# A change to a kernel

A Trainium2 kernel in raw Bass. Each change is traced through the code before it is run; then its result is given, and at the end why.

## The inputs

From the reference program:

~~~python
D_MODEL = 1024
BATCH = 1
SEQ = 512
DEPTH = 1
CHUNK = 64
Q_BLOCK = 128
HEAD_DIM = 64
H_FOX = 8
H_CHK = 8
W_FOX = H_FOX * HEAD_DIM
W_CHK = H_CHK * HEAD_DIM
LEFT_CHUNKS = 8
MAX_REL = 128
N_REL = 2 * MAX_REL + 1
N_BRANCH = 2
D_FF = 4 * D_MODEL
EPS = 1e-6
NEG = -1e30
N_IN = 3 * W_FOX + H_FOX + 3 * W_CHK + N_BRANCH * D_MODEL
SPLITS = tuple(np.cumsum([W_FOX, W_FOX, W_FOX, H_FOX, W_CHK, W_CHK, W_CHK]).tolist())
DEPTH_2 = 2
N_EVEN = (DEPTH_2 + 1) // 2
N_ODD = DEPTH_2 // 2
DN_ALPHA = (2.0 * DEPTH_2) ** 0.25
DN_BETA = (8.0 * DEPTH_2) ** -0.25
LN_EPS = 1e-5
RMS_EPS = 1e-6
GLA_HEADS = 4
GLA_DK = 64
GLA_DV = 128
GLA_GATE_RANK = 16
GLA_TAU = 16.0
GLA_QK = GLA_HEADS * GLA_DK
GLA_V = GLA_HEADS * GLA_DV
GLA_SPLITS = (GLA_QK, GLA_QK, GLA_V, GLA_V, GLA_GATE_RANK)
GLA_IN = sum(GLA_SPLITS)
GLA_OFFSETS = tuple(int(o) for o in np.cumsum(GLA_SPLITS)[:-1])
RW_HEADS = 8
RW_N = 64
RW_W = RW_HEADS * RW_N
RW_DECAY_RANK = 64
RW_A_RANK = 64
RW_GATE_RANK = 160
def setup_inputs(seed=0):
    out = dict(first_inputs(seed))
    for name, value in second_inputs(seed + 1).items():
        if name != "x":
            out[name + "_2"] = value
    return out
def setup_inputs(seed=0):
    import zlib
    import numpy as np
    out = dict(_drawn_inputs(seed))
    spreads = {}
    factors = {'norm1': 7.732,
     'norm2': 3.188,
     'gla_gate_b_2': 7.721,
     'gla_norm_g_2': 8.0,
     'rwkv_w2_2': 2.979,
     'rwkv_a0_2': 8.0,
     'rwkv_k_k_2': 8.0,
     'rwkv_k_a_2': 8.0,
     'rwkv_r_k_2': 3.261,
     'rwkv_ln_g_2': 8.0,
     'rwkv_ln_b_2': 8.0,
     'mla_q_norm_g_2': 8.0,
     'mla_w_q_b_2': 3.131,
     'mla_kv_norm_g_2': 8.0}
    for name, (base, spread) in spreads.items():
        noise = np.random.default_rng([zlib.crc32(name.encode()), seed]).standard_normal(out[name].shape)
        drawn = base * np.exp(spread * noise) if base else spread * noise
        out[name] = __import__('jax').numpy.asarray(drawn.astype(out[name].dtype))
    for name, factor in factors.items():
        out[name] = (out[name] * factor).astype(out[name].dtype)
    return out
~~~

## The kernel

This version passes the check below. Parts that the changes do not touch are left out, as marked.

~~~python
import math
from contextlib import ExitStack
import numpy as np
import concourse.bass as bass
from concourse import mybir
F32 = mybir.dt.float32
F32R = mybir.dt.float32r
BF16 = mybir.dt.bfloat16
I32 = mybir.dt.int32
ACT = mybir.ActivationFunctionType
ALU = mybir.AluOpType
AX = mybir.AxisListType
# ... lines 13 to 16 left out
NT = T // P
# ... lines 18 to 22 left out
RNCH = T // RC
# ... lines 24 to 37 left out
    def __init__(self, eng, signal, before=0):
        self.eng, self.counter, self.before, self.n = eng, signal, before, 0
# ... lines 40 to 43 left out
class Core:
# ... lines 45 to 55 left out
    def sig(self, name):
        if name not in self.counters:
            self.counters[name] = Signal(self.ctx.enter_context(self.nc.semaphore(name)))
        return self.counters[name]
    def ended(self, **counts):
        for name, n in counts.items():
# ... lines 62 to 71 left out
def constants(core, A):
    nc, ctx = core.nc, core.ctx
    core.x = core.sb(ctx, "x", [P, KD, T])
    core.ident = core.sb(ctx, "ident", [P, P])
    core.ones = core.sb(ctx, "ones", [P, 32])
    core.mean_ones = core.sb(ctx, "mean_ones", [P, P])
    core.head_ones = core.sb(ctx, "head_ones", [P, P])
    core.centre = core.sb(ctx, "centre", [P, P])
    core.head_ident = core.sb(ctx, "head_ident", [P, HD])
    core.chunk_mask = core.sb(ctx, "chunk_mask", [P, P], BF16)
    core.tri = core.sb(ctx, "tri", [P, 2, P])
    core.in_chunk = core.sb(ctx, "in_chunk", [P, CPT, HD])
    core.scan_keep = core.sb(ctx, "scan_keep", [P, T])
    core.pick_pair_head = core.sb(ctx, "pick_pair_head", [P, 4, P])
    core.of_own_half = core.sb(ctx, "of_own_half", [P, HD])
# ... lines 87 to 97 left out
    places, at = [], 0
    for name, src in vectors:
# ... lines 100 to 102 left out
        places.append((name, src, at, n))
        at += n
    core.places, core.row_tiles = places, -(-at // P)
    core.vec = core.sb(ctx, "vec", [P, core.row_tiles * P])
    core.v = {name: core.vec[:, at:at + n] for name, _, at, n in places}
# ... lines 108 to 143 left out
    core.AH = core.sb(ctx, "act_hi", [P, KD, T], F32R)
    core.AL = core.sb(ctx, "act_lo", [P, KD, T], F32R)
class Span:
    def __init__(self, signal, n):
        self.sem, self.before = signal.sem, signal.base
        signal.base += n
    def at(self, n):
        return self.sem, n + self.before
# ... lines 152 to 165 left out
        self.pair, self.which = pair, which
# ... lines 167 to 195 left out
        load.before, self.users[room] = self.users.get(room), load
# ... lines 197 to 321 left out
EDGE = 4
# ... lines 323 to 328 left out
class Gemm:
    BANKS, FEW = 6, 2
    def __init__(self, core, ctx, jobs, norms=(), first_parts=9, slots=5, few_banks=None, bank=None, given=0, few_first=None,
                 pair=None, ahead=None, home=None):
        self.core, self.ctx, self.weights, self.jobs, self.early = core, ctx, core.weights, jobs, first_parts
# ... lines 334 to 346 left out
        while n < len(tiles):
            behind = next((name for name in norms if starts[name] == n + EDGE), None)
            ahead = next((name for name in norms if starts[name] == n), None)
            if behind or ahead:
                self.edges[behind or ahead, "tail" if behind else "head"] = len(self.subs)
                for h in range(2):
                    for i in range(EDGE):
                        group = 1 if behind else (EDGE, 2)[h] if i == 0 else 0 if i < (EDGE, 2)[h] else 1
# ... lines 355 to 363 left out
        few, before = False, {}
# ... lines 365 to 594 left out
    def __init__(self, core, g, jobs, norm, high_at, low_at, sums_at, made_at, extra, extra_free, splits, free=None,
                 high_free=None):
        self.core, self.g, self.w, self.norm, self.splits, self.free = core, g, core.weights, norm, splits, free
# ... lines 598 to 618 left out
        core, half, w = self.core, T // 2, self.w
# ... lines 620 to 639 left out
        before = None
# ... lines 641 to 724 left out
        for k, after in enumerate(self.splits):
# ... lines 726 to 764 left out
        for k, after in enumerate(self.splits):
# ... lines 766 to 826 left out
class Shift(Hook):
# ... lines 828 to 833 left out
    def vector_after(self, e, n):
        if n == self.behind:
# ... lines 836 to 843 left out
    def __init__(self, core, alpha=1.0, x_ready=always):
# ... lines 845 to 875 left out
class SevenRelu(ReluSquared):
    DVE_STEPS, DVE_TAKES = (0, 0), (0, 1)
    def __init__(self, core, tiles, *places):
        super().__init__(*places)
# ... lines 880 to 993 left out
    def __init__(self, core, src, high, low, after=(-1,) * KD):
        self.src, self.high, self.low, self.after = src, high, low, after
# ... lines 996 to 998 left out
        for k, after in enumerate(self.after):
# ... lines 1000 to 1002 left out
        for k, after in enumerate(self.after):
# ... lines 1004 to 1013 left out
        self.tile, self.func, self.after = tile, func, after
        self.done = Span(core.sig("through"), len(after))
    def scalar_after(self, e, n):
        for k, after in enumerate(self.after):
# ... lines 1018 to 1023 left out
        self.k, self.cols, self.h, self.after, self.before = k, cols, h, after, before
class Norm(Hook):
    RING, LATE_SQUARES, POOL_LOWS = T * 4, False, (1, 3, 5)
    def __init__(self, core, src, n, squares, high=None, low=None, in_place=True, g=None, b=None, eps=0.0, features=D,
                 spans=HALVES, level=(-1, -1), root=(0, 0), scale=(-1, -1), ready=None, readers=(), lane=0, free=None, free_bank=None):
        self.core, self.src, self.n, self.high, self.low, self.in_place = core, src, n, high, low, in_place
# ... lines 1030 to 1047 left out
        place = 0
        for i, q in enumerate(squares):
            q.n, width = i, q.cols.stop - q.cols.start
            place = -(-place // width) * width
            q.at = place % self.RING
            place += width
# ... lines 1054 to 1188 left out
class LayerNorm(Norm):
    LATE_SQUARES, POOL_LOWS = True, (1, 3)
    def __init__(self, core, mean=(0, 0), centre=(-1, -1), **kinds):
# ... lines 1192 to 1197 left out
    def gpsimd(self, e):
# ... lines 1199 to 1205 left out
        for h, span in enumerate(HALVES):
            for i in range(EDGE - 1):
                e.wait_ge(*self.ready(EDGE + i, h))
                e.wait_ge(*self.totalled.at(EDGE - 1 + h * (EDGE - 1) + i))
                e.tensor_tensor(total[:, span], total[:, span], self.src(EDGE + i)[:, span], ALU.add)\
# ... lines 1211 to 1236 left out
    def tensor(self, e, a, b):
        for h, span in enumerate(HALVES):
            if a <= self.mean_before[h] < b:
                out = self.core.stat_bank[h][:, 0:T // 2]
                e.wait_ge(*self.totalled.at(self.totals[h]))
                e.matmul(out, self.core.mean_ones[:, :], self.core.norm_total[:, span], start=True, stop=False)
                e.wait_ge(*self.ready(self.n - 1, h))
                e.matmul(out, self.core.mean_ones[:, :], self.src(self.n - 1)[:, span], start=False, stop=True)\
# ... lines 1245 to 1258 left out
def norm_space(core, ctx, layer_norms=True, at=None, bank=None):
# ... lines 1260 to 1265 left out
    core.norm_squares = buffer("norm_squares", [P, Norm.RING])
    core.norm_stat = buffer("norm_stat", [P, 2, 3, P])
    if layer_norms:
        core.norm_total = buffer("norm_total", [P, T])
    else:
        core.norm_y = buffer("norm_y", [P, 4, T // 2])
    core.stat_bank = bank or [core.ps(ctx, f"norm_bank{n}", [P, T]) for n in range(2)]
# ... lines 1273 to 1276 left out
def behind(core, gemm, name, before, **kinds):
# ... lines 1278 to 1284 left out
def rms_between(core, g, name, before, g_vec, in_place):
    tail, head, a, b, kinds = behind(core, g, name, before, g=g_vec, in_place=in_place, eps=1e-6)
# ... lines 1287 to 1292 left out
def ln_between(core, g, name, before, layer, half):
    tail, head, a, b, kinds = behind(core, g, name, before, g=core.v[f"ln_g{layer}{half}"],
# ... lines 1295 to 1297 left out
    return LayerNorm(core, squares=squares, mean=(a + 1.5, head + 0.5), centre=(a, b), level=(a + 1, b),
                     root=(a + 4.0, head + 3.25), scale=([(b - 1, 0, 4, 2, 1), (b, 4, KD, 2, 0)], b), **kinds)
WINDOW = 2 * P
class Start(Hook):
    EARLY, LATE = (0, 1), (2, 3)
    def __init__(self, core, ctx, A, x_tok_at, scratch_at, bank):
        self.core, self.source, self.bank = core, A["x"][0].rearrange("(t p) d -> t p d", p=P), bank
# ... lines 1305 to 1313 left out
        self.loaded_g, self.loaded_rows = Span(core.sig("loaded_g"), 16), Span(core.sig("loaded_rows"), 16 * len(core.places))
# ... lines 1315 to 1328 left out
    def sync_first(self, e):
        core, weights = self.core, self.core.weights
# ... lines 1331 to 1336 left out
        for _, src, at, n in core.places:
# ... lines 1338 to 1340 left out
        core, g = self.core, self.gemm
# ... lines 1342 to 1346 left out
        core.n_ident = chain.n
# ... lines 1348 to 1350 left out
        core.n_masks = chain.n
    def tensor(self, e, a, b):
# ... lines 1353 to 1365 left out
        for place, t in enumerate(self.LATE, 1):
            if a <= place < b:
                self.turn(e, t)
        if a <= 3 < b:
            e.wait_ge(*self.kept_x.at(2 * NT))
            e.wait_ge(*self.loaded_rows.at(16 * len(self.core.places)))
# ... lines 1372 to 1452 left out
class PairAttention(Hook):
# ... lines 1454 to 1456 left out
    def __init__(self, core, bank, places, queries, keys, values, out, added, ready, before=None, apart=False, turn=2,
                 split=None):
        self.core, self.UNITS = core, len(places)
        self.PAIRS = self.UNITS // 8
        self.TURN, self.VALUES, self.OUT, self.RING = turn, turn + 1, turn + 2, turn + 1
        last, step = places[-1], places[-1] - places[-2]
        self.places = list(places) + [last + step * (n + 1) for n in range(self.OUT + 1)]
        self.queries, self.keys, self.values, self.out, self.added, self.ready = queries, keys, values, out, added, ready
        self.before, self.apart, self.split = before, apart, split
# ... lines 1466 to 1477 left out
    def steps_in(self, a, b):
        return [m for m in self.steps if a <= self.places[m] < b]
# ... lines 1480 to 1608 left out
def pair_attention_space(core, ctx, at=None):
# ... lines 1610 to 1614 left out
    core.pair_attention_space = ([tile[:, n, :] for tile in probs for n in range(tile.shape[1])], probs_T,
                                 core.sb(ctx, "far_min", [P, 4]), core.sb(ctx, "neg_max", [P, 4]), core.sb(ctx, "exp_sums", [P, 4]),
                                 core.sb(ctx, "inverse_sums", [P, 4]))
class WideMask(Hook):
    def __init__(self, core, ctx):
        self.core, self.tile = core, core.sb(ctx, "wide_mask", [P, T], BF16)
# ... lines 1621 to 1652 left out
class Forget(Hook):
    def __init__(self, core, ctx, fa, scratch_at, forget_bias, qs, ks):
        H = 8
        self.H, self.core, self.fa, self.qs, self.ks, self.forget_bias = H, core, fa, qs, ks, forget_bias
# ... lines 1657 to 1663 left out
    def place(self, g, n):
        self.g, self.n = g, n
    def wait(self, e):
        e.wait_ge(*self.row.at(16))
        e.wait_ge(*self.ones.at(1))
    def vector_after(self, e, n):
        z, steps = self.z[:, :], self.steps
        if n == self.n:
            e.wait_ge(*self.loaded.at(16))
            e.wait_ge(*self.g.act_of(self.g.subs[n]))
            e.memset(self.one[:, :], 1.0)
            e.tensor_scalar(z, self.fa[0:self.H, :], self.bias[:, 0:1], None, ALU.add).then_inc(steps.sem, 1)
            e.wait_ge(*steps.at(1))
            e.scalar_tensor_tensor(out=self.mag[:, :], in0=z, scalar=-1.0, in1=z, op0=ALU.mult, op1=ALU.max)\
             .then_inc(steps.sem, 1)
        if n == self.n + 2:
            e.wait_ge(*self.exps.at(2))
            e.scalar_tensor_tensor(out=self.log_f[:, :], in0=z, scalar=0.0, in1=self.soft[:, :], op0=ALU.min,
                                   op1=ALU.subtract).then_inc(steps.sem, 1)
            e.wait_ge(*steps.at(3))
            e.tensor_tensor_scan(self.cum[:, :], self.one[:, :], self.log_f[:, :], 0.0, ALU.mult, ALU.add)\
             .then_inc(steps.sem, 1)
            e.wait_ge(*steps.at(4))
            e.tensor_scalar(self.cum[:, :], self.cum[:, :], -1.0, None, ALU.mult).then_inc(steps.sem, 1)
    def scalar_after(self, e, n):
        if n == self.n + 1:
            e.wait_ge(*self.steps.at(2))
            e.activation(self.mag[:, :], self.mag[:, :], ACT.Exp, scale=-1.0).then_inc(self.exps.sem, 1)
            e.wait_ge(*self.exps.at(1))
            e.activation(self.soft[:, :], self.mag[:, :], ACT.Ln, bias=1.0).then_inc(self.exps.sem, 1)
    def gpsimd_first(self, e):
        e.dma_start(self.bias[:, :], self.forget_bias[0].rearrange("(h o) -> h o", o=1)).then_inc(self.loaded.sem, 16)
        e.memset(self.qs[HD:HD + 1, :, :], -1.0).then_inc(self.ones.sem, 1)
        e.wait_ge(*self.ones.at(1))
    def gpsimd(self, e):
        e.wait_ge(*self.steps.at(5))
        e.dma_start(self.ks[HD:HD + 1, :, :].rearrange("p h t -> p (h t)"), self.cum[:, :]).then_inc(self.row.sem, 16)
EXTENDED = MAX_REL * 2 + 1 + P - 1
class Relative(Hook):
    def __init__(self, core, ctx, rel_bias, scratch, near, window, extended_at):
        H = 8
        self.H, self.core, self.rel_bias, self.scratch, self.near, self.window = H, core, rel_bias, scratch, near, window
        self.ext = core.alias("rel_extended", [H, EXTENDED], F32, extended_at)
        self.far = core.sb(ctx, "rel_far", [P, H])
        self.loaded, self.extended = Span(core.sig("rel_loaded"), 16), Span(core.sig("rel_extended"), 1)
        self.stored, self.windows = Span(core.sig("rel_stored"), 16), Span(core.sig("rel_windows"), 32)
        self.made = Span(core.sig("rel_made"), 2)
    def wait(self, e):
        e.wait_ge(*self.made.at(2))
    def gpsimd_first(self, e):
        e.dma_start(self.ext[:, 0:2 * MAX_REL + 1], self.rel_bias[0]).then_inc(self.loaded.sem, 16)
    def gpsimd(self, e):
        H, last, ext, near = self.H, 2 * MAX_REL, self.ext, self.near
        e.wait_ge(*self.loaded.at(16))
        e.tensor_copy(ext[:, last + 1:EXTENDED], ext[:, last:last + 1].broadcast_to([H, EXTENDED - last - 1]))\
         .then_inc(self.extended.sem, 1)
        e.wait_ge(*self.extended.at(1))
        e.dma_start(self.scratch, ext[:, :]).then_inc(self.stored.sem, 16)
        e.wait_ge(*self.stored.at(16))
        e.dma_start(self.window[:, :, :], bass.AP(self.scratch.tensor, 1, [[1, P], [EXTENDED, H], [1, WINDOW]]))\
         .then_inc(self.windows.sem, 16)
        e.dma_start(self.far[:, :], bass.AP(self.scratch.tensor, last, [[0, P], [EXTENDED, H]]),
                    allow_slow_non_contiguous=True).then_inc(self.windows.sem, 16)
        e.wait_ge(*self.windows.at(32))
        e.tensor_tensor(near[:, :, :], spread(self.far[:, :], WINDOW, 2), self.window[:, :, ::-1], ALU.subtract)\
         .then_inc(self.made.sem, 1)
        e.wait_ge(*self.made.at(1))
        e.tensor_tensor(near[:, :, WINDOW - P:WINDOW], near[:, :, WINDOW - P:WINDOW],
                        spread(self.core.chunk_mask[:, :], H), ALU.add).then_inc(self.made.sem, 1)
class Rope(Hook):
    STEPS = 12
    def __init__(self, core, ctx, A, scratch_at, first):
        self.core, self.first, self.tiles = core, first, []
        self.positions, self.freq = A["positions_2"], A["rope_freq"]
        self.pos = core.alias("rope_pos", [P, T], I32, scratch_at)
        self.turns, self.over, self.angle, self.shifted = (
            core.alias(f"rope_{s}", [P, T], F32, scratch_at + (n + 1) * T * 4)
            for n, s in enumerate(("turns", "over", "angle", "shifted")))
        self.cosine, self.sine = (core.sb(ctx, f"rope_{s}", [P, T]) for s in ("cos", "sin"))
        self.rate, self.sign = core.sb(ctx, "rope_rate", [P, 1]), core.sb(ctx, "rope_sign", [P, 1])
        self.parity = core.alias("rope_parity", [P, HD], F32, scratch_at + 5 * T * 4)
        self.loaded, self.marked = Span(core.sig("rope_loaded"), 32), Span(core.sig("rope_marked"), 2)
# ... lines 1746 to 1753 stand in the diff
        self.again = x, places, Span(self.core.sig("rope_again"), 16 * len(places))
    def wait(self, e, n):
        e.wait_ge(*self.tiles[n][6][2].at(16 * len(self.tiles[n][4])))
    def wait_again(self, e):
        e.wait_ge(*self.again[2].at(16 * len(self.again[1])))
    def swap(self, e, n):
        x, swapped, there, _, _, _, (swaps, _, _), part = self.tiles[n]
        e.wait_ge(*there)
        for two in range(2):
            e.dma_start(swapped[part.start + two:part.stop:2, :], x[part.start + 1 - two:part.stop:2, :]).then_inc(swaps.sem, 16)
    def place(self, e, n):
        x, _, _, behind, places, _, (_, turned, placed), _ = self.tiles[n]
        e.wait_ge(*turned.at(3 if behind is not None else 3 * NT))
        for rows, dst in places:
            e.dma_start(dst, x[rows, :]).then_inc(placed.sem, 16)
    def turn(self, e, n):
        x, swapped, _, _, _, _, (swaps, turned, _), _ = self.tiles[n]
        e.wait_ge(*self.table.at(2))
        e.wait_ge(*swaps.at(32))
        quarters = [slice(t * P, (t + 1) * P) for t in range(NT)]
        for q in quarters:
            e.tensor_tensor(swapped[:, q], swapped[:, q], self.sine[:, q], ALU.mult).then_inc(turned.sem, 1)
            e.tensor_tensor(x[:, q], x[:, q], self.cosine[:, q], ALU.mult).then_inc(turned.sem, 1)
        e.wait_ge(*turned.at(2 * NT))
        for q in quarters:
            e.tensor_tensor(x[:, q], x[:, q], swapped[:, q], ALU.add).then_inc(turned.sem, 1)
    def load(self, e):
        e.dma_start(self.pos[:, :], self.positions[0].partition_broadcast(P)).then_inc(self.loaded.sem, 16)
        e.dma_start(self.rate[:, :], self.freq).then_inc(self.loaded.sem, 16)
        e.memset(self.parity[:, :], 1.0).then_inc(self.marked.sem, 1)
        e.wait_ge(*self.marked.at(1))
        e.affine_select(out=self.parity[:, :], in_=self.parity[:, :], compare_op=ALU.not_equal, fill=-1.0, base=0,
# ... lines 1786 to 1797 stand in the diff
            self.place(e, n)
    def vector_after(self, e, n):
        step = n - self.first
        if 0 <= step <= self.STEPS:
            self.table_step(e, step)
        for x, swapped, there, behind, _, scale, (swaps, turned, _), part in self.tiles:
            if n == behind:
                x, swapped = x[part, :], swapped[part, :]
                e.wait_ge(*there)
                e.wait_ge(*self.table.at(2))
                e.wait_ge(*swaps.at(32))
                e.scalar_tensor_tensor(out=swapped, in0=swapped, scalar=scale, in1=self.sine[part, :], op0=ALU.mult,
                                       op1=ALU.mult).then_inc(turned.sem, 1)
                e.scalar_tensor_tensor(out=x, in0=x, scalar=scale, in1=self.cosine[part, :], op0=ALU.mult, op1=ALU.mult)\
                 .then_inc(turned.sem, 1)
                e.wait_ge(*turned.at(2))
                e.tensor_tensor(x, x, swapped, ALU.add).then_inc(turned.sem, 1)
    def table_step(self, e, step):
        ts, stt = e.tensor_scalar, e.scalar_tensor_tensor
        angle, turns, shifted, over = (x[:, :] for x in (self.angle, self.turns, self.shifted, self.over))
        if step == 0:
            e.wait_ge(*self.loaded.at(32))
            ins = e.tensor_copy(angle, self.pos[:, :])
        else:
            e.wait_ge(*self.made.at(step))
        if step == 1:
            ins = ts(angle, angle, self.rate[:, 0:1], None, ALU.mult)
        elif step == 2:
            ins = ts(turns, angle, 1.0 / (2 * np.pi), ROUND, ALU.mult, ALU.add)
        elif step == 3:
            ins = ts(turns, turns, -ROUND, None, ALU.add)
        elif 4 <= step <= 6:
            ins = stt(out=angle, in0=turns, scalar=-TWO_PI[step - 4], in1=angle, op0=ALU.mult, op1=ALU.add)
        elif step == 7:
            ins = ts(shifted, angle, np.pi / 2, None, ALU.add)
        elif step == 8:
            ins = ts(over, shifted, np.pi, None, ALU.is_gt)
        elif step == 9:
            ins = stt(out=shifted, in0=over, scalar=-2 * np.pi, in1=shifted, op0=ALU.mult, op1=ALU.add)
        elif step == 10:
            ins = ts(angle, angle, PI_IN, -PI_IN, ALU.min, ALU.max)
        elif step == 11:
            ins = ts(shifted, shifted, PI_IN, -PI_IN, ALU.min, ALU.max)
        elif step == 12:
            e.wait_ge(*self.marked.at(2))
            ins = e.tensor_reduce(self.sign[:, 0:1], self.parity[:, :], AX.X, ALU.min)
        ins.then_inc(self.made.sem, 1)
    def scalar_after(self, e, n):
        if n == self.first + self.STEPS + 1:
            e.wait_ge(*self.made.at(self.STEPS + 1))
            e.activation(self.cosine[:, :], self.shifted[:, :], ACT.Sin).then_inc(self.table.sem, 1)
            e.activation(self.sine[:, :], self.angle[:, :], ACT.Sin, scale=self.sign[:, 0:1]).then_inc(self.table.sem, 1)
class RopeLoad(Hook):
    def __init__(self, rope, free):
        self.rope, self.free = rope, free
    def gpsimd(self, e):
        e.wait_ge(*self.free)
        self.rope.load(e)
class RopeFirst(Hook):
    def __init__(self, rope):
        self.rope = rope
    def gpsimd(self, e):
        self.rope.swap(e, 0)
class Results:
    def __init__(self, signal, names):
        self.counter, self.names = signal, list(names)
        self.index = {name: n + 1 for n, name in enumerate(self.names)}
        assert len(self.index) == len(self.names)
        self.marked = 0
    def mark(self, instruction, name):
        assert self.names[self.marked] == name, (self.names[self.marked], name)
        self.marked += 1
        instruction.then_inc(self.counter.sem, 1)
    def at(self, name, it=0, ahead=0):
        return self.counter.at(it * len(self.names) + (ahead * len(self.names) + self.index[name]))
    def before(self, it):
        return self.counter.at(it * len(self.names))
class Named(Span):
    def __init__(self, signal, names):
        super().__init__(signal, len(names))
# ... lines 1878 to 1885 left out
class Gla(Hook):
    STEP, SPACING = 9.0, 2.5
    def __init__(self, core, ctx, A, first, at, tiles, bank):
        self.core, self.first, self.bank = core, first, bank
# ... lines 1890 to 1925 left out
    def now(self, a, b, place):
        return a <= self.first + place < b
# ... lines 1928 to 2159 left out
class FirstPair(Hook):
# ... lines 2161 to 2167 left out
        self.core, self.rw, self.first, self.gla = core, rw, first, gla
# ... lines 2169 to 2173 left out
        core.recurrent_at = hid_at
        core.recurrent = decay, rate, gate, _ = [core.alias(f"rw_{s}", [P, 4, T], F32, hid_at + n * 4 * T * 4)
                                                 for n, s in enumerate(("decay", "rate", "gate", "spare"))]
# ... lines 2177 to 2193 left out
    def now(self, a, b, place):
        return a <= self.first + place < b
# ... lines 2196 to 2214 left out
    def tensor(self, e, a, b):
        core, pe = self.core, self.pe
# ... lines 2217 to 2225 left out
        for place, (name, free, bank) in zip(self.RATES, rates):
            if self.now(a, b, place):
# ... lines 2228 to 2268 left out
    def scalar(self, e, a, b):
# ... lines 2270 to 2279 left out
        for place, (name, bank, dst, bias) in zip(self.SIGMOIDS, sigmoids):
            if self.now(a, b, place):
# ... lines 2282 to 2987 left out
class States(Hook):
# ... lines 2989 to 2991 left out
    def __init__(self, core, o, y, q, G, S, gate, squares, stat, early, bank):
        self.core, self.o, self.y, self.q, self.G, self.S, self.gate = core, o, y, q, G, S, gate
        self.squares, self.stat, self.early = squares, stat, early
        self.step_bank, self.y_banks, self.stat_bank, self.root_bank = bank[3], bank[4:6], bank[6], bank[7]
        places = [(self.step_at(n), 0, f"S{n}") for n in range(1, RNCH)]
        for kind, (name, at) in enumerate((("centre", self.CENTRE), ("var", self.VAR), ("root", self.ROOT))):
            places += [(at[t], 1 + kind, f"{name}{t}") for t in range(NT)]
        fin = lambda t: [f"{s}{t}" for s in ("yr", "yg", "out")]
        level = lambda t: [f"var{t}", f"inverse{t}"]
        self.pe = Named(core.sig("rws_pe"), [f"{s}{n}" for _, _, name in sorted(places) for s, n in
# ... lines 3002 to 3202 left out
def plan(core, A):
# ... lines 3204 to 3245 left out
    for layer, mixed in enumerate(("even_w_out_2", "mla_w_out_2")):
# ... lines 3247 to 3265 left out
        if layer == 0:
# ... lines 3267 to 3269 left out
            for quad in range(4):
                if quad < 2:
                    jobs[f"v{quad}"] = TokenJob(w, f"v{quad}", 2, lambda k, n=quad: [
                        (i, 1, 0, T, kv_b[:, i, 8 * n:8 * n + 8, HD:2 * HD]) for i in range(2)])
                if quad:
                    add(f"qr{quad}", 1, 6, heads(q_b, 6, quad, HD, ROPE))
                add(f"kn{quad}", 2, 2, heads(kv_b, 2, 2 * quad, 0, HD, 2), group=2)
                if quad == 0:
                    add(f"qr{quad}", 1, 6, heads(q_b, 6, quad, HD, ROPE))
                add(f"qn{quad}", 2, 6, heads(q_b, 6, 2 * quad, 0, HD))
CHUNKS = [(0, 6), (6, 8), (14, 8)]
RW_ORDER = (4, 0, 12, 5, 1, 6, 2, 7, 3, 8, 9, 10, 11, 13)
def first_attentions(core, ctx, A, scratch, o, o_at, wide, wide_at):
# ... lines 3283 to 3288 left out
    core.ahead = tuple(core.alias(f"ahead_{s}", [P, KD * P], F32R, ahead_at + n * KD * P * 4) for n, s in enumerate(("hi", "lo")))
    pair_attention_space(core, ctx)
    core.causal_mask = core.sb(ctx, "causal_mask", [P, T], BF16)
# ... lines 3292 to 3311 left out
    forget.place(g, g.last_sub(J["fa"], 0).n)
# ... lines 3313 to 3337 left out
def mix_and_ffn(core, ctx, A, o, o_at, wide, wide_at):
# ... lines 3339 to 3385 left out
    shift.behind = g.start_of(J["gla_v"])
# ... lines 3387 to 3392 left out
    core.first_pair = FirstPair(core, ctx, A, wide, hid_at, wide_at + 15 * T * 4, gate_at + T * 4, gla.last_at, g.start_of(J["rw"]), gla, bank[2:8])
    core.first_pair.g = g
# ... lines 3395 to 3401 left out
    def __init__(self, core, layer, tmp, hid_hi, hid_lo, mixed, token_end=None):
        J = core.jobs
        self.core, self.layer = core, layer
# ... lines 3405 to 3438 left out
def even_out_to_end(core, ctx, A, o, o_at, out):
# ... lines 3440 to 3444 left out
    norm_space(core, ctx, at=norm_at, bank=bank[6:8])
# ... lines 3446 to 3461 left out
    v = core.alias("mla_v", [P, NT, 2 * T], F32, values_at)
    k_pe = core.alias("mla_k_pe", [P, T], F32, norm_at + 7 * size)
    qr, swapped = (core.alias(f"mla_{s}", [P, 2, T], F32, act_at + (n * KD + 6) * size) for n, s in
                   enumerate(("qr", "swapped")))
    pair_attention_space(core, ctx, (o_at + 6 * size, norm_at, norm_at + 2 * size))
    act = operand_of(core.AH, core.AL)
    end = TokenEnd(core, ctx, A, out, values_at, norm_at + 4 * size)
    odd = SwigluFfn(core, 1, tmp, hid_hi, hid_lo, ["mix1"], token_end=end)
    def normed(e, s, k):
        ffn.second_norm.wait(e, s, k)
    def x_placed(e, s, k):
        if s.u == 0:
            ffn.second_norm.wait_placed(e)
    def kv_normed(e, s, k):
        kv_norm.wait(e, s, k)
    def q_normed(e, s, k):
        q_norm.wait(e, s, k)
    for name, epilogue in (("kv", Keep(tile_of(o, 6))), ("q", Keep(tile_of(o)))):
        J[name].bind(act, normed, epilogue)
    turning = slice(HD, HD + ROPE)
    J["k_pe"].keep_weights(core, ctx)
    J["k_pe"].bind(lambda s, k: core.x[:, k, :], lambda e, s, k: ffn.second_norm.wait_placed(e), KeepSum(k_pe[turning, :], HD))
    for n in range(2):
        J[f"v{n}"].bind(operand_of(kv_hi, kv_lo), kv_normed, Keep(lambda u, n=n: v[:, u, n * T:(n + 1) * T]))
    scale = -(HD + ROPE) ** -0.5
    for quad in range(4):
        J[f"kn{quad}"].bind(operand_of(kv_hi, kv_lo), always, KeepHeads(lambda h, quad=quad: ks[:, quad % 2, h, :]))
        J[f"qr{quad}"].bind(act, q_normed, Keep(lambda u, quad=quad: qr[:, quad % 2, :]))
        J[f"qn{quad}"].bind(act, always, KeepHeads(lambda h, quad=quad: qs[:, quad % 2, h, :], scale=scale))
    names = ffn.names + ["kv", "q", "k_pe"]
    names += ["v0", "kn0", "qr0", "qn0", "v1", "qr1", "kn1", "qn1", "qr2", "kn2", "qn2", "qr3", "kn3", "qn3"]
    split = MixSplit(core, tile_of(o), tile_of(core.AH), tile_of(core.AL), SPLIT_STEPS, core.weights.used.at(J["qn3"].parts[-1].g + 1))
    J["mix1"].bind(act, split.ready, Residual(core, DN_ALPHA, x_placed))
    g = Gemm(core, ctx, [J[name] for name in names + odd.names], norms=("up00", "kv", "up10"), few_banks=J["v1"], bank=bank, given=8,
             few_first=J["mix0a"], pair=J["mix1"])
    states.g = g
    ffn.norms(g, "kv")
    end.place(g, core.stat_bank, J["down11"], J["last0"], (J["last0"], J["last1"]), g.made.at(g.last_sub(J["up12"], 15).made))
    head, v0 = g.edges["kv", "head"], g.start_of(J["v0"])
    kv_norm = Norm(core, tile_of(o, 6), 2, [Square(k, WHOLE, 0, head + 4 + k, head + 7) for k in range(2)],
                   tile_of(kv_hi), tile_of(kv_lo), g=core.v["kv_g"], eps=1e-6, features=MLA_KV, spans=(WHOLE,),
                   level=(head + 6,), root=(head + 9,), scale=(head + 8,), readers=(v0,),
                   ready=lambda k, h: J["kv"].epilogue.there(g, g.sub_of(J["kv"], k, 1)))
    there = [g.last_sub(J["q"], k).n for k in range(6)]
    q_norm = Norm(core, tile_of(o), 6, [Square(k, WHOLE, 0, there[k], there[min(k | 3, 5)] + 1.5) for k in range(6)],
                  tile_of(core.AH), tile_of(core.AL), g=core.v["q_g"], eps=1e-6, features=MLA_Q, spans=(WHOLE,),
                  level=(v0 - 1,), root=(v0 + 3,), scale=(v0 + 2,), readers=(g.start_of(J["qr0"]),), lane=1,
                  free=kv_norm.summed.at(2), free_bank=kv_norm.inverted.at(1),
                  ready=lambda k, h: J["q"].epilogue.there(g, g.sub_of(J["q"], k, 1)))
    odd.norms(g, None)
    rope = Rope(core, ctx, A, values_at, g.start_of(J["up00"]) + 4)
    wide_mask = WideMask(core, ctx)
    splits = [g.start_of(J["down00"]) + 2 + k for k in range(4)]
    extra = norm_at + 14 * KD * P, tmp_at + size
    even_seven = SevenProducts(core, g, [J["up01"], J["up02"]], ffn.first_norm, core.wide_at, o_at, norm_at, norm_at + 8 * KD * P,
                               extra, [ffn.first_norm.hi.at(2 * KD), g.act_of(g.last_sub(J["up00"], 10))], splits, high_free=rope.table.at(2))
    rope.add(k_pe, swapped[:, 1, :], g.dve_of(g.last_sub(J["k_pe"], 0)), v0 + 3,
             [(turning, ks[turning, 0, h, :]) for h in range(4)], scale, turning)
    rope.add_again(k_pe, [(turning, ks[turning, 1, h, :]) for h in range(4)])
    for quad in range(4):
        sub = g.last_sub(J[f"qr{quad}"], 0)
        rope.add(qr[:, quad % 2, :], swapped[:, quad % 2, :], g.act_of(sub), None if quad else sub.n + 1,
                 [(slice(32 * h, 32 * h + 32), qs[HD:HD + ROPE, quad % 2, h, :]) for h in range(4)])
    def ready(e, n):
        if n % 8 == 0:
            e.wait_ge(*g.act_of(g.last_sub(J[f"qn{n // 16}"], n // 8 % 2)))
        if n % 16 == 0:
            if n == 0:
                wide_mask.wait(e)
                rope.wait(e, 0)
            elif n == 16:
                rope.wait_again(e)
            rope.wait(e, n // 16 + 1)
    def causal(head, keys):
        return wide_mask.tile[:, T - keys:T]
    def of_quad(tensor):
        return lambda head: tensor[0:HD + ROPE, head // 4 % 2, head % 4, :]
    places = []
    for quad in range(4):
        span = [(g.last_sub(J[f"qn{quad}"], 1).n, 4.1)] if quad else []
# ... lines 3542 to 3548 stand in the diff
                        lambda kt, head: v[:, kt, HD * head:HD * head + HD], tile_of(o), causal, ready, turn=3, split=split)
    split.attention = mla
    splits = [g.start_of(J["down10"]) + 2 + k for k in range(4)]
    odd_seven = SevenProducts(core, g, [J["up11"], J["up12"]], odd.first_norm, core.wide_at, o_at, norm_at, norm_at + 8 * KD * P,
                              (norm_at + 14 * KD * P, tmp_at + size), [g.dve_of(g.last_sub(J["up10"], 11))], splits)
    g.late = range(g.start_of(J["v1"]), g.start_of(J["mix1"]))
    g.run(wide_mask, states, RopeLoad(rope, states.dve.of("lo3")), ffn.first_norm, even_seven, ffn.second_norm, kv_norm, RopeFirst(rope), q_norm, rope, mla,
          odd.first_norm, odd_seven, end)
    core.stage_no += 1
SPLIT_STEPS = (51, 52, 53, 54, 55, 57)
LAST_PLACES = [0.5, 0.7, 0.9] + [1.03 + 0.11 * n for n in range(13)]
def places_over(span, n, behind):
    total, found = sum(t for _, t in span) - behind, []
    for i in range(n):
        left = behind + (i + 0.5) / n * total
        for sub, t in span:
            if left < t:
                found.append(sub + left / t)
                break
            left -= t
    return found
class TokenResidual(Epilogue):
    ACT_TAKES = (0, 0)
    def __init__(self, token_end, half):
        self.token_end, self.half = token_end, half
    def scalar(self, e, g, s):
        return
    def vector(self, e, g, s):
        x = self.token_end.rows(s.u, self.half)
        e.wait_ge(*g.finished(s))
        e.wait_ge(*self.token_end.kept.at(2 * s.u + self.half + 1))
        e.tensor_tensor(x, x, s.acc, ALU.add).then_inc(g.dve.sem, 1)
class TokenEnd(Hook):
    def __init__(self, core, ctx, A, out, x_at, rows_at):
        self.core, self.out = core, out[0].rearrange("(t p) d -> t p d", p=P)
        self.sources = A["ln_g_2"][1, 1], A["ln_b_2"][1, 1]
        self.x = core.alias("end_x", [P, NT, D], F32, x_at)
        self.g_rows, self.b_rows = (core.alias(f"end_{s}", [P, D], F32, rows_at + n * D * 4) for n, s in enumerate("gb"))
        self.stats, self.moments = core.sb(ctx, "end_stats", [P, NT, 2, 6]), core.sb(ctx, "end_moments", [P, NT, 2])
        self.level, self.inverse, self.root = (core.sb(ctx, f"end_{s}", [P, NT]) for s in ("level", "inverse", "root"))
        self.loaded, self.stored = Span(core.sig("end_loaded"), 32), Span(core.sig("end_stored"), 16 * 2 * NT)
        self.turned, self.kept = Span(core.sig("end_turned"), 2 * NT), Span(core.sig("end_kept"), 2 * NT)
        self.counted, self.gathered = Span(core.sig("end_counted"), 2 * NT), Span(core.sig("end_gathered"), NT)
        self.levelled, self.inverted = Span(core.sig("end_levelled"), NT), Span(core.sig("end_inverted"), NT)
        self.rooted = Span(core.sig("end_rooted"), NT)
        self.centred, self.done = Span(core.sig("end_centred"), 2 * NT), Span(core.sig("end_done"), 2 * NT)
    def place(self, g, bank, before, beside, last, rows_free):
        self.g, self.bank, self.before, self.rows_free = g, bank, before, rows_free
        self.turn_at = g.start_of(beside) + 2.0
        self.subs = [[g.last_sub(job, t) for job in last] for t in range(NT)]
    def rows(self, t, half):
        return self.x[:, t, half * T:(half + 1) * T]
    def gpsimd(self, e):
        e.wait_ge(*self.rows_free)
        for dst, src in zip((self.g_rows, self.b_rows), self.sources):
            e.dma_start(dst[:, :], src.partition_broadcast(P)).then_inc(self.loaded.sem, 16)
    def tensor(self, e, a, b):
        for t in range(NT):
            if a <= self.turn_at + t / 2 < b:
                if t == 0:
                    e.wait_ge(*self.g.dve_of(self.g.last_sub(self.before, KD - 1)))
                    e.wait_ge(*self.rows_free)
                for half in range(2):
                    if t:
                        e.wait_ge(*self.kept.at(2 * t + half - 1))
                    for k in range(4):
                        last = e.transpose(self.bank[half][:, k * P:(k + 1) * P],
                                           self.core.x[:, 4 * half + k, t * P:(t + 1) * P], self.core.ident[:, :])
                    last.then_inc(self.turned.sem, 1)
    def scalar(self, e, a, b):
        for t in range(NT):
            if a <= self.turn_at + t / 2 < b:
                for half in range(2):
                    e.wait_ge(*self.turned.at(2 * t + half + 1))
                    e.activation(self.rows(t, half), self.bank[half][:, :], ACT.Copy).then_inc(self.kept.sem, 1)
    def scalar_after(self, e, m):
        for t in range(NT):
            if m == self.subs[t][1].n:
                e.wait_ge(*self.inverted.at(t + 1))
                e.activation(self.root[:, t:t + 1], self.inverse[:, t:t + 1], ACT.Sqrt).then_inc(self.rooted.sem, 1)
# ... lines 3629 to 3668 left out
        core.wide, core.wide_at = wide, wide_at
# ... lines 3670 to 3678 left out
        core.leading = operand_of(core.AH, core.AL)
# ... lines 3680 to 3691 left out
        core = Core(nc, ctx)
        scratch = nc.dram_tensor("rel_scratch", (8, EXTENDED), F32, kind="Internal").ap()
        core.weights, core.jobs, core.free_wide = Weights(core, ctx), {}, ExitStack()
# ... lines 3695 to 3715 left out
~~~

## The check

Each version is built for the chip and then run in the instruction-level simulator with its race detector on. The run must end, and the outputs must be finite and agree with the reference within bounds. A version can fail by a data race, a semaphore race, a deadlock, NaN or inf, wrong values, a read of memory that it has not written, or a refusal by the build. The simulator fills memory that was never written with NaN and refuses most reads of bytes that still belong to an earlier tile.

## Change 1, to the kernel above

~~~diff
--- before.py
+++ after.py
@@ -1746,8 +1746,8 @@
         self.made, self.table = Span(core.sig("rope_made"), self.STEPS + 1), Span(core.sig("rope_table"), 2)
     def add(self, x, swapped, there, behind, places, scale=1.0, part=slice(0, P)):
         n = len(self.tiles)
-        counts = [Span(self.core.sig("rope_swapped"), 32), Span(self.core.sig("rope_turned"), 3 if behind is not None else 3 * NT),
-                  Span(self.core.sig("rope_placed"), 16 * len(places))]
+        counts = [Span(self.core.sig(f"rope_swapped{n % 2}"), 32), Span(self.core.sig("rope_turned"), 3 if behind is not None else 3 * NT),
+                  Span(self.core.sig(f"rope_placed{n % 2}"), 16 * len(places))]
         self.tiles.append((x, swapped, there, behind, places, scale, counts, part))
         return n
     def add_again(self, x, places):
@@ -1786,12 +1786,12 @@
                         pattern=[[-2, HD]], channel_multiplier=1).then_inc(self.marked.sem, 1)
         e.wait_ge(*self.marked.at(2))
     def gpsimd(self, e):
+        self.swap(e, 1)
         self.place(e, 0)
-        self.swap(e, 1)
+        self.place(e, 1)
         x, places, placed = self.again
         for rows, dst in places:
             e.dma_start(dst, x[rows, :]).then_inc(placed.sem, 16)
-        self.place(e, 1)
         for n in range(2, len(self.tiles)):
             self.swap(e, n)
             self.turn(e, n)
@@ -3542,7 +3542,7 @@
         if quad < 3:
             rotary, keys, plain = (g.start_of(J[f"{s}{quad + 1}"]) for s in ("qr", "kn", "qn"))
             span += [(rotary, 4.1), (keys, 1.4), (keys + 1, 1.4), (plain, 4.1)]
-            places += places_over(span, 16, 2.0)
+            places += places_over(span, 16, 2.0 if quad else 3.4)
         else:
             places += [span[0][0] + place for place in LAST_PLACES]
     mla = PairAttention(core, bank[2:8], places, of_quad(qs), of_quad(ks),
~~~

### Trace

1. The hunks, in order.
 - `add`: swap and placement counts move from `rope_swapped` and `rope_placed` to two semaphores each, named by `n % 2`. `rope_turned` stays shared.
 - `Rope.gpsimd`: the order was place 0, swap 1, again, place 1. It becomes swap 1, place 0, place 1, again. Buffers: `qr`, `swapped`, `k_pe`, `qs`, `ks`.
 - `places`: quad 0 passes `behind` 3.4 instead of 2.0, which moves the 16 attention steps of quad 0.

2. Counts by tile. Tile 0 is `k_pe`, and tiles 1 to 4 are `qr` quads 0 to 3. The even tiles 0, 2, 4 share `rope_swapped0` with bases 0, 32, 64. Tiles 1 and 3 share `rope_swapped1` with bases 0 and 32. Each tile places four DMAs, so `rope_placed0` has bases 0, 64, 128 and `rope_placed1` has 0, 64. Every user goes through the `counts` spans in the tuple, so `wait`, `place`, `swap` and `turn` follow the new names. Net growth is two semaphores. The total is not printed.

3. Does swap 1 need the wait it lost? Formerly `place(0)` stood ahead of it with `turned.at(3)`. Swap 1 writes `swapped[:, 0, :]`, while tile 0 uses `swapped[:, 1, :]`, so the bytes differ. Its source `qr[:, 0, :]` is covered by `e.wait_ge(*there)`, which is `g.act_of` of the last `qr0` sub. The destination lies in `act_lo` tile 6, last needed by matmuls of jobs before `qr0`. The Trainium skill's TensorE page says matmuls complete in program order, so completion of `qr0` covers those reads. `q_norm` writes only six tiles, 0 to 5.

4. Can swap 1 now be in flight with swap 0? Yes: nothing on the Pool queue awaits swap 0 first. The DMA page warns that two DMAs in flight on one semaphore can fill each other's counts. Here they increment `rope_swapped0` and `rope_swapped1`, so each wait at 32 is met only by its own pair. Swap 2 returns to `rope_swapped0`, but `place(0)` has waited for `turned` 3, and Vector increments that only after its wait at 32. Swap 3 follows `place(1)` and `turned` 6 in the same way. Swap 4 follows Pool's own turn of tile 2.

5. Is there a cycle? Pool now waits for ACT on `qr0` before placing tile 0. Vector turns tile 0 at `v0 + 3` from swap 0, issued by `RopeFirst`. The order is `v0, kn0, qr0, qn0`; `qr0` needs `q_normed`, whose hook precedes `rope` in `g.run`. Only attention awaits `rope.wait(e, 0)`, and its first place lies in `qr1`. Vector turns tile 1 one sub after `qr0`, needing swap 1, which needs no placement. No loop forms.

6. `rope_turned`: Vector brings it to 3 then 6. Pool's `turn` of tile 2 begins at base 6 only after `place(1)` waited for 6. Its midway wait is 6 + 8 = 14, its end 18. Vector's tile 1 wait at 5 cannot be fed by Pool.

7. Can place 2 feed the wait `rope_placed0 >= 64`? Place 2 follows `act_of` for `qr1`. With the new places, unit 0 sits at 3.4 + 0.2375 = 3.6375 of 4.1, or `qr1` + 0.887, formerly 0.556. That is still inside the `qr1` sub, so the PE wait is taken within its span. How finely `Gemm` slices a sub is left out. Formerly placements 0 and 1 shared one count with this wait, so the new arrangement separates the neighbours that run closest together.

8. `again` comes later, after `turned` 6. It reads finished `k_pe`, writes `ks[turning, 1]`, and is awaited at unit 16 on its own count. `kn1` fills rows 0 to 63 and this fills rows 64 to 95.

9. Does `places_over` still give 16? The total is 11.0 - 3.4 = 7.6. Unit 8 is at 7.44, `qn1` + 0.13. Unit 15 is at 10.7625, `qn1` + 0.942, formerly 0.932. Quad 1 starts in the second `qn1` sub, so order is monotone. Quad 0 scores still precede `qr2`, so place 3 and `qn2` overwrite `qs` slot 0 after those reads, by PE order. `qr2` overwrites `qr[:, 0]` after unit 0 has awaited placement 1.

10. No fault follows from the printed lines. The riskiest new access is swap 1 overlapping swap 0, closed by the separate `rope_swapped{n % 2}` counts and the two halves of `swapped`. The remaining doubt is step 7's slicing and the unprinted attention steps. The forecast is a pass.

Verdict before the run: it passes the check (chance of passing: 83 in 100).

### Result

The version passed the check.

## Why change 1 passed

A near version failed with a semaphore race:

~~~text
SemaphoreRace: Pool (I-13096) increments semaphore 221:rope_swapped from 32 to 48 and is not ordered after DVE (I-23853)'s wait for it >= 32, which can be met by Pool (I-13087) (incremented it to 16), Pool (I-13088) (incremented it to 32) and also by Pool (I-13088) (incremented it to 32) and this update: on hardware the wait may pass after either.
~~~

From that version to this one:

~~~diff
--- before.py
+++ after.py
@@ -1747,6 +1747,6 @@
     def add(self, x, swapped, there, behind, places, scale=1.0, part=slice(0, P)):
         n = len(self.tiles)
-        counts = [Span(self.core.sig("rope_swapped"), 32), Span(self.core.sig("rope_turned"), 3 if behind is not None else 3 * NT),
-                  Span(self.core.sig("rope_placed"), 16 * len(places))]
+        counts = [Span(self.core.sig(f"rope_swapped{n % 2}"), 32), Span(self.core.sig("rope_turned"), 3 if behind is not None else 3 * NT),
+                  Span(self.core.sig(f"rope_placed{n % 2}"), 16 * len(places))]
         self.tiles.append((x, swapped, there, behind, places, scale, counts, part))
         return n
~~~

The easiest place to break was the early `self.swap(e, 1)`. In the passing kernel it stood behind `self.place(e, 0)`, whose `e.wait_ge(*turned.at(3 ...))` is met only after Vector has passed `e.wait_ge(*swaps.at(32))` for tile 0. With swap 1 first, nothing on Pool holds its increments behind that Vector wait.

The near version kept one `rope_swapped`. Its message shows the result: Pool I-13096 takes the semaphore from 32 to 48, not ordered after DVE I-23853's wait for 32. I-13087 and I-13088 are likely swap 0's two DMAs, I-13096 swap 1's first, and the wait tile 0's.

`Span(self.core.sig(f"rope_swapped{n % 2}"), 32)` gives tiles 0 and 1 separate semaphores. Tile 2 reuses tile 0's, but swap 2 comes after `self.place(e, 0)`; tile 3 reuses tile 1's after `self.place(e, 1)`. Swap 4 follows Pool's own wait in `self.turn(e, 2)`. The bytes differ too: `swapped[:, 0, :]` against `swapped[:, 1, :]`.

The rule behind the message: an increment that a wait does not count must be ordered after the wait or after the increments that the wait counts. The Trainium skill's DMA page warns likewise about two DMAs in flight on one semaphore. The message names no `rope_placed` fault; splitting only `rope_swapped` is not run.

On a chip. No chip run of this version is shown, and a pass in the simulator leaves that open.

The trace in hindsight. The forecast was right. Step 4 decided it: it saw swap 1 in flight with swap 0 and closed that with the separate counts, and it followed the reuse by swaps 2, 3 and 4. Step 3 had found the lost `turned.at(3)` wait.

One number is false, in step 9: unit 15 "formerly 0.932". With 2.0 the place is 2.0 + 15.5/16 × 9.0 = 10.71875, and 3.81875/4.1 is 0.931. Nothing rests on it.

Step 7 left open how `Gemm` slices a sub, and step 3 rests on an address, `act_at`, whose assignment is not printed. The result settles both only for the simulator's check.

To carry over. When a DMA is issued earlier past a wait, check whether that wait also ordered its semaphore increments behind another engine's wait on the same count. If it did, check that the increments are still ordered after that wait or after the increments it counts, or that the counts now lie on separate semaphores and each reuse is still ordered.
